# A change to a kernel

A Trainium2 kernel in raw Bass. Each change is traced through the code before it is run; then its result is given, and at the end why.

## The inputs

From the reference program:

~~~python
D_MODEL = 1024
BATCH = 1
SEQ = 1024
DEPTH = 1
MIX_WIDTH = D_MODEL
HG_HEADS = 4
HG_DK = 128
HG_DV = 128
HG_KEY_WIDTH = HG_HEADS * HG_DK
HG_VAL_WIDTH = HG_HEADS * HG_DV
HG_CHUNK = 64
ATT_HEADS = 8
ATT_KV_HEADS = 2
ATT_GROUP = ATT_HEADS // ATT_KV_HEADS
ATT_HD = 64
ATT_Q_WIDTH = ATT_HEADS * ATT_HD
ATT_KV_WIDTH = ATT_KV_HEADS * ATT_HD
WINDOW = 128
ATT_BLOCK = 128
HG_COLS = 2 * HG_KEY_WIDTH + 2 * HG_VAL_WIDTH
ATT_COLS = ATT_Q_WIDTH + 2 * ATT_KV_WIDTH
IN_COLS = HG_COLS + ATT_COLS
D_FF = 2816
CONV_W = 3
EPS = 1e-6
POOL_WINDOWS = (2, 4, 8, 16)
N_POOL_GROUPS = len(POOL_WINDOWS)
POOL_GROUP_DIM = D_MODEL // 8
POOL_W = N_POOL_GROUPS * POOL_GROUP_DIM
FOX_HEADS = 8
FOX_HEAD_DIM = 64
FOX_W = FOX_HEADS * FOX_HEAD_DIM
Q_BLOCK = 128
OFF_POOL = 0
OFF_Q = OFF_POOL + POOL_W
OFF_K = OFF_Q + FOX_W
OFF_V = OFF_K + FOX_W
OFF_F = OFF_V + FOX_W
OFF_GP = OFF_F + FOX_HEADS
OFF_GF = OFF_GP + D_MODEL
IN_W = OFF_GF + D_MODEL
N_MEM = 256
X_HEADS = 4
def setup_inputs(seed=0):
    out = dict(first_inputs(seed))
    for name, value in second_inputs(seed + 1).items():
        if name != "x":
            out[name + "_2"] = value
    return out
def setup_inputs(seed=0):
    import zlib
    import numpy as np
    out = dict(_drawn_inputs(seed))
    spreads = {}
    factors = {'b_attn': 3.208,
     'hg_norm_w': 4.715,
     'sinks': 8.0,
     'norm_ffn_w': 3.562,
     'conv_b': 4.933,
     'conv_b_2': 8.0}
    for name, (base, spread) in spreads.items():
        noise = np.random.default_rng([zlib.crc32(name.encode()), seed]).standard_normal(out[name].shape)
        drawn = base * np.exp(spread * noise) if base else spread * noise
        out[name] = __import__('jax').numpy.asarray(drawn.astype(out[name].dtype))
    for name, factor in factors.items():
        out[name] = (out[name] * factor).astype(out[name].dtype)
    return out
~~~

## The kernel

This version passes the check below. Parts that the changes do not touch are left out, as marked.

~~~python
from contextlib import ExitStack
import concourse.bass as bass
from concourse import mybir
F32 = mybir.dt.float32
F32R = mybir.dt.float32r
BF16 = mybir.dt.bfloat16
I32 = mybir.dt.int32
U8 = mybir.dt.uint8
ALU = mybir.AluOpType
ACT = mybir.ActivationFunctionType
AX = mybir.AxisListType
P = 128
# ... lines 13 to 23 left out
HG = 4
# ... lines 25 to 94 left out
def program(nc, a, out):
# ... lines 96 to 109 left out
    with ExitStack() as ctx:
# ... lines 111 to 127 left out
        SC = sb("SC", [P, 6144])
# ... lines 129 to 148 left out
        PS = ctx.enter_context(nc.psum_tensor("PS", [P, 8, HALF], F32))
# ... lines 150 to 159 left out
        zq1 = dram("zq1", (HG * P, T))
        zf1 = dram("zf1", (HG * P, T))
        zg1 = dram("zg1", (HG * P, T))
# ... lines 163 to 232 left out
        class Enter(Stage):
# ... lines 234 to 266 left out
            def scalar(self, act):
# ... lines 268 to 291 left out
                def rstd(g, j, n):
                    act.wait_ge(*self.sq(j + n))
                    act.activation(natural[:, 10 + j:10 + j + n], natural[:, j:j + n], ACT.Ln, bias=eps, scale=1.0 / D).then_inc(self.ln.sem, 1)
                    act.wait_ge(*self.ln(g + 1))
                    act.activation(natural[:, 20 + j:20 + j + n], natural[:, 10 + j:10 + j + n], ACT.Exp, scale=-0.5).then_inc(self.rs.sem, 1)
                    act.wait_ge(*self.rs(g + 1))
                act.wait_ge(consts_ready, N_CONSTS)
                for h in range(2):
# ... lines 300 to 303 left out
                    rstd(h, 4 * h, 4)
# ... lines 305 to 316 left out
                rstd(2, 8, 2)
# ... lines 318 to 419 left out
        class HalfNorm:
            def __init__(self, phases, banks, y=None, residual=None, store=False, on_tensor=()):
# ... lines 422 to 429 left out
                self.ln, self.rstd_ready = s("ln", n), s("rstd", own)
# ... lines 431 to 518 left out
            def root(self, act, h, p):
                act.wait_ge(*self.ln[h](p + 1))
                act.activation(self.rstd_at(h, p), self.buf(2, h), ACT.Exp, scale=-0.5).then_inc(self.rstd_ready[h].sem, 1)
# ... lines 522 to 525 left out
            def rstd(self, act, h, p):
                self.logarithm(act, h, p)
                self.root(act, h, p)
# ... lines 529 to 557 left out
            def renew_block(self, dve, b):
                at = slice(HALF + b * P, HALF + (b + 1) * P)
                x, t = XT[:, :, at], sc((0, 3)[b % 2] * T, T).rearrange("p (k n) -> p k n", n=P)
                rstd = PS[:, self.banks[1][0], b * P:(b + 1) * P].rearrange("p (o n) -> p o n", o=1).to_broadcast([P, KT, P])
# ... lines 562 to 566 left out
                dve.tensor_tensor(t, x, rstd, ALU.mult).then_inc(self.u_ready[1].sem, 1)
# ... lines 568 to 601 left out
        class Join(Stage):
# ... lines 603 to 612 left out
            def tile(self, pe, n):
# ... lines 614 to 619 left out
                if n == 0:
                    pe.wait_ge(*first.lo(1))
                    pe.wait_ge(*first.o_lo(HG - 1))
# ... lines 623 to 633 left out
            def scalar(self, act):
# ... lines 635 to 639 left out
                for n in range(2 * KT):
# ... lines 641 to 643 left out
                    if n == KT + 1:
                        norm.rstd(act, 0, 0)
                    if n >= KT + 2 and t < 6:
                        norm.high(act, 0, (2 * t - 4, 2 * t - 3))
                norm.rstd(act, 1, 0)
# ... lines 649 to 663 left out
        class FFN(Stage):
# ... lines 665 to 774 left out
            def scalar(self, act):
# ... lines 776 to 785 left out
                def ups(g, first=0, last=False):
                    for f in range(2):
# ... lines 788 to 795 left out
                        if last:
                            act.wait_ge(*self.u_full(self.n))
                        act.activation((self.lastH if last else self.AH)[:, f, :], self.p, ACT.Copy).then_inc(self.hi.sem, 1)
# ... lines 799 to 804 left out
                ups(FG - 1, last=True)
# ... lines 806 to 809 left out
                if self.second:
# ... lines 811 to 813 left out
                    for m in range(KT):
# ... lines 815 to 817 left out
                        if m == 1:
                            then.rstd(act, 0, 0)
                    then.rstd(act, 1, 0)
# ... lines 821 to 835 left out
            def vector(self, dve):
# ... lines 837 to 857 left out
                def ups(g, first=0, last=False):
                    free = self.y_free if first else self.ps_free
                    for f in range(2):
# ... lines 861 to 876 left out
                        aH_, aL_ = (self.lastH, self.lastL) if last else (self.AH, self.AL)
# ... lines 878 to 892 left out
                ups(FG - 1, last=True)
# ... lines 894 to 936 left out
        class First(Stage):
# ... lines 938 to 950 left out
            def setup(self):
# ... lines 952 to 971 left out
                self.sq, self.ss, self.l2, self.r2, self.n1, self.n2, self.hi, self.lo = (
                    s(x) for x in ("sq", "ss", "l2", "r2", "n1", "n2", "hi", "lo"))
# ... lines 974 to 1068 left out
            def head_step(self, pe, h, p):
# ... lines 1070 to 1100 left out
                if p == 4:
                    pe.wait_ge(*self.kc(h + 1))
                    pe.wait_ge(*self.v_loaded(h * 16 + 16))
                    if h:
                        pe.wait_ge(*self.n1(h))
# ... lines 1106 to 1119 left out
            def window(self, pe):
# ... lines 1121 to 1132 left out
                def turn(u):
                    k0, nk = self.window_keys(u % 8)
                    pe.wait_ge(*self.p_ready(2 * u + 2))
                    pe.wait_ge(*(self.pt_done(u) if u >= 1 else self.l2(HG)))
# ... lines 1137 to 1140 left out
                def values(u):
# ... lines 1142 to 1146 left out
                    pe.wait_ge(*(self.wo_lo(u - 1) if u >= 2 else self.n1(HG)))
# ... lines 1148 to 1152 left out
                for t in range(16 + 3):
                    if t < 16:
                        scores(t)
                    if t == 0:
                        self.sums(pe, HG - 1)
# ... lines 1158 to 1163 left out
            def tensor(self, pe):
# ... lines 1165 to 1171 left out
                for h in range(HG):
# ... lines 1173 to 1177 left out
            def scalar(self, act):
# ... lines 1179 to 1193 left out
                    for what, i, seg, pos in self.CHUNKS:
                        for part in range(self.parts(what)):
                            if n < self.AHEAD:
                                j = tile if tile < 4 else tile - 2
                                z = sc(j * T, T)
                            else:
                                j, z = 2 + tile % 2, aLf[:, tile % 2, :]
                            first = part % 2 == 0
                            if first and uses[j]:
                                act.wait_ge(*self.zst[j](uses[j]))
                            act.wait_ge(*self.q_full(n + 1))
                            o, ps = z[:, half(part % 2)], PS[:, n % 2, :]
                            f = 2 * i + part // 2
                            if what == "f":
                                e = act.activation(o, ps, ACT.Sigmoid)
                            elif what == "g":
                                e = act.activation(o, ps, ACT.Silu)
                            elif what == "q":
                                e = act.activation(o, ps, ACT.Copy, scale=HG_SCALE)
                            elif what == "a":
                                e = act.activation(o, ps, ACT.Identity, bias=prm[:, 0, battn + f:battn + f + 1])
                            elif what == "kv" and part < 2:
                                e = act.activation(o, ps, ACT.Identity, bias=pc("b_attn", 4))
                            else:
                                e = act.activation(o, ps, ACT.Copy)
                            e.then_inc(self.q_done.sem, 1)
                            n += 1
                            if what in ("mk", "mv") or not first:
                                act.wait_ge(*self.q_done(n))
                                rows = slice(f * P, (f + 1) * P)
                                vt = v1.rearrange("(t p) n -> p t n", p=P)
                                if what in ("f", "g", "q", "a"):
                                    store(j, {"f": zf1, "g": zg1, "q": zq1, "a": aq1}[what][rows, :], z, what + str(f))
                                elif what == "v":
                                    store(j, vt[:, 2 * part - 2:2 * part + 2, i * CH:(i + 1) * CH], z.rearrange("p (t n) -> p t n", t=4), f"v{i}{part // 2}")
                                elif what == "mk":
                                    store(j, mk[i * CH:(i + 1) * CH, :].rearrange("(f p) n -> p f n", p=P), o.rearrange("p (f n) -> p f n", f=2), "mk")
                                elif what == "mv":
                                    store(j, mv[:, i * CH:(i + 1) * CH].rearrange("(t p) n -> p t n", p=P), o.rearrange("p (t n) -> p t n", t=2), "mv")
                                elif part == 1:
                                    store(j, ak1[:, :], z, "k")
                                else:
                                    store(j, vt[:, :, 512:640], z.rearrange("p (t n) -> p t n", t=NBLK), "kv")
                                tile += 1
                            yield
                def load(dst, src, loaded, *names):
                    for name in names:
                        act.wait_ge(*stored[name])
                    act.dma_start(dst, src).then_inc(loaded.sem, 16)
                def load_rows(dst, src, h, loaded, what):
                    load(dst, src[h * P:(h + 1) * P, :], loaded, what + str(h))
                def load_values(h):
                    load(self.v.rearrange("p (c n) -> p c n", c=NBLK), v1.rearrange("(c p) n -> p c n", p=P)[:, :, h * P:(h + 1) * P],
                         self.v_loaded, f"v{h // 2}0", f"v{h // 2}1")
                def logarithm(h):
                    act.wait_ge(*self.fk(h * 2 + 1))
                    act.wait_ge(*(self.mr(h * LEVELS) if h else self.fk(2)))
                    act.activation(self.E[0], self.F if h else self.E[0], ACT.Ln).then_inc(self.lnf.sem, 1)
                evacuated = evacuations()
                for n in range(self.AHEAD):
                    if n == 1:
                        for k in range(KT):
                            act.wait_ge(*self.m_full(k + 1))
                            if k == 0:
                                act.wait_ge(*self.enter.stored[1](32))
                            act.activation(UM[0][:, k, :], self.memory_tile(k), ACT.Copy, scale=pc("mem_g_2", k)).then_inc(self.m_hi.sem, 1)
                    if n == 2:
                        load(self.KE, zf1[0:P, :], self.f_loaded, "f0")
                        load_rows(self.q, zq1, 0, self.q_loaded, "q")
                    if n == 4:
                        logarithm(0)
                    if n == 5:
                        for j in range(2):
                            act.wait_ge(*self.zst[j](uses[j]))
                        load_values(0)
                    next(evacuated)
                for j in range(2, 4):
                    act.wait_ge(*self.zst[j](uses[j]))
                def squares(h):
                    act.wait_ge(*self.oo(h + 1))
# ... lines 1274 to 1282 stand in the diff
                    def decay(l):
                        act.wait_ge(*self.dd(h * 14 + 2 * (l + 1)))
                        act.activation(self.E[l % 2], self.E[l % 2], ACT.Exp).then_inc(self.ex.sem, 1)
                    if p == 0:
                        if h:
                            squares(h - 1)
                            load_values(h)
                        decay(0)
                        act.wait_ge(*self.scan(h * 8 + 8))
                        act.activation(self.ends.rearrange("p (n t) -> p n t", t=1),
                                       self.b.rearrange("p (n t) -> p n t", n=NBLK)[:, :, P - 1:P], ACT.Exp).then_inc(self.e0.sem, 1)
                        act.activation(self.Q0, self.b, ACT.Exp).then_inc(self.e0.sem, 1)
                        act.wait_ge(*self.de(h + 1))
                        act.activation(self.KE, self.KE, ACT.Exp).then_inc(self.ee.sem, 1)
                    if p == 1:
                        decay(1)
                        if h + 1 < HG:
                            act.wait_ge(*self.fk(h * 2 + 2))
# ... lines 1301 to 1307 stand in the diff
                    if p == 4:
                        act.wait_ge(*self.tk(h + 1))
                        act.activation(self.KET, pair(1), ACT.Copy).then_inc(self.kc.sem, 1)
                        decay(4)
                    if p == 5:
                        if h:
                            act.wait_ge(*self.n2(h))
                            act.dma_start(o1[(h - 1) * P:h * P, :], self.o).then_inc(self.o_stored.sem, 16)
                        load_rows(self.g, zg1, h, self.g_loaded, "g")
                        decay(5)
                    if p == 6:
                        decay(6)
                    if p == 7 and h + 1 < HG:
                        act.wait_ge(*self.mr(h * LEVELS + LEVELS))
                        act.wait_ge(*self.q0(h + 1))
                        load_rows(self.q, zq1, h + 1, self.q_loaded, "q")
                    if h == HG - 1:
                        if p == 6:
                            load_queries(0)
                        if p == 7:
                            act.wait_ge(*self.kv(HG))
                            load_keys(0)
                            load_keys(1)
                        if p == 8:
                            act.wait_ge(*self.mr(HG * LEVELS))
                            act.wait_ge(*self.q0(HG))
                            load_queries(1)
                            load_queries(2)
                def load_queries(t):
                    load(self.wQ[t], aq1[t * P:(t + 1) * P, :], self.w_loaded[t // 2], f"a{t}")
                def load_keys(g):
                    for r in range(2):
                        load(self.wK[g][r * 64:(r + 1) * 64, :], ak1[g * 64:(g + 1) * 64, :], self.w_loaded[g], "k")
                for h in range(HG):
                    for p in range(self.STEPS):
                        head_step(h, p)
                        if p == 8 and h + 1 < HG:
                            logarithm(h + 1)
                        if p:
                            next(evacuated)
                last = HG - 1
# ... lines 1349 to 1355 stand in the diff
                    nm, den = self.columns(1, u), self.columns(3, u)
                    act.activation(self.columns(2, u), self.columns(2, u), ACT.Exp).then_inc(self.es.sem, 1)
                    for i in range(4):
                        x = self.wP[u % 3][:, i * CH:i * CH + nk * P]
                        e = act.activation(x, x, ACT.Exp, bias=nm[:, i:i + 1], scale=0.125, accum_out=den[:, i:i + 1])
                    e.then_inc(self.e_done.sem, 1)
                def turned(u):
                    n = self.window_keys(u % 8)[1] * HALF
                    act.wait_ge(*self.pt_full(u + 1))
                    if u >= 2:
                        act.wait_ge(*self.wo_full(u - 1))
                    act.activation(sc((3 + u % 2) * T, n), pair(1)[:, 0:n], ACT.Copy).then_inc(self.pt_done.sem, 1)
                def high(u):
                    g, b = u // 8, u % 8
                    act.wait_ge(*self.wo_full(u + 1))
                    act.activation(UH[:, 4 + 2 * g:6 + 2 * g, b * P:(b + 1) * P], PS[:, 6 + u % 2, 0:CH].rearrange("p (t n) -> p t n", t=2),
                                   ACT.Copy).then_inc(self.wo_hi.sem, 1)
                for t in range(16 + 4):
                    if 0 <= t - 4 < 16:
                        high(t - 4)
                    if 0 <= t - 2 < 16:
                        turned(t - 2)
                    if t < 16:
                        probs(t)
                    if t in self.HEADS_AT:
# ... lines 1381 to 1389 stand in the diff
                return sm[:, what * 8 + (u % 2) * 4:what * 8 + (u % 2) * 4 + 4]
            def vector(self, dve):
                for k in range(KT):
                    dve.wait_ge(*self.m_hi(k + 1))
                    dve.scalar_tensor_tensor(out=UM[1][:, k, :], in0=self.memory_tile(k), scalar=pc("mem_g_2", k), in1=UM[0][:, k, :].bitcast(F32),
                                             op0=ALU.mult, op1=ALU.subtract).then_inc(self.m_lo.sem, 1)
                def halves(t, m):
                    v = t.rearrange("p (n h m) -> p n h m", h=2, m=m)
                    return v[:, :, 0, :], v[:, :, 1, :]
                def normed(h):
                    dve.wait_ge(*self.r2(h + 1))
                    dve.scalar_tensor_tensor(out=self.o, in0=pair(3), scalar=pc("hg_norm_w"), in1=self.R,
                                             op0=ALU.mult, op1=ALU.mult).then_inc(self.n1.sem, 1)
                def gated(h):
                    dve.wait_ge(*self.n1(h + 1))
                    dve.wait_ge(*self.g_loaded(h * 16 + 16))
                    dve.tensor_tensor(self.o, self.o, self.g, ALU.mult).then_inc(self.n2.sem, 1)
                def head_step(h, p):
                    def exponents(l):
                        m = 64 >> l
                        b0, b1 = halves(self.b, m)
                        e0, e1 = halves(self.E[l % 2], m)
                        ref = b0[:, :, m - 1:m].to_broadcast([P, T // (2 * m), m])
                        if l >= 2:
                            dve.wait_ge(*self.mr(h * LEVELS + (l - 1)))
                        dve.tensor_tensor(e0, ref, b0, ALU.subtract).then_inc(self.dd.sem, 1)
                        dve.tensor_tensor(e1, b1, ref, ALU.subtract).then_inc(self.dd.sem, 1)
                    def decayed(l):
                        m = 64 >> l
                        e0, e1 = halves(self.E[l % 2], m)
                        m0, m1 = halves(self.M[l % 2], m)
                        k0, _ = halves(self.k, m)
                        _, q1 = halves(self.q, m)
                        dve.wait_ge(*self.ex(h * LEVELS + (l + 1)))
                        if l >= 2:
                            dve.wait_ge(*self.pl(h * 8 + l))
                        dve.tensor_tensor(m0, k0, e0, ALU.mult)
                        dve.tensor_tensor(m1, q1, e1, ALU.mult).then_inc(self.mr.sem, 1)
                    def placed(l):
                        m = 64 >> l
                        g = P // (2 * m)
                        dve.wait_ge(*self.pl(h * 8 + (l + 2)))
                        dve.wait_ge(*self.pr(h * 8 + (l + 1)))
                        mask = lvl[:, 6 - l:7 - l, :].rearrange("p o (g h m) -> p o g h m", h=2, m=m)[:, :, :, 1, :]
                        st = self.ST.rearrange("p (n g h m) -> p n g h m", n=NBLK, h=2, m=m)[:, :, :, 1, :]
                        dve.copy_predicated(st, mask.to_broadcast([P, NBLK, g, m]),
                                            self.level[l % 2].rearrange("p (n g m) -> p n g m", n=NBLK, m=m)).then_inc(self.pr.sem, 1)
                    if p == 0:
                        dve.wait_ge(*self.f_loaded(h * 16 + 16))
                        if h:
                            dve.wait_ge(*self.mr(h * LEVELS))
                        F = self.F if h else self.E[0]
                        dve.tensor_scalar(F, self.f if h else self.KE, omlb[:, h:h + 1], lb[:, h:h + 1], ALU.mult, ALU.add).then_inc(self.fk.sem, 1)
                        dve.wait_ge(*self.fk(h * 2 + 1))
                        dve.tensor_scalar(self.k, F, -1.0, 1.0, ALU.mult, ALU.add).then_inc(self.fk.sem, 1)
                        dve.wait_ge(*self.fk(h * 2 + 2))
                        dve.wait_ge(*self.lnf(h + 1))
                        for n in range(NBLK):
                            s = slice(n * P, (n + 1) * P)
                            dve.tensor_tensor_scan(self.b[:, s], ones[:], self.E[0][:, s], 0.0, ALU.mult, ALU.add).then_inc(self.scan.sem, 1)
                        dve.wait_ge(*self.scan(h * 8 + 8))
                        exponents(0)
                        bc = self.b.rearrange("p (n t) -> p n t", n=NBLK)
                        dve.tensor_tensor(self.KE.rearrange("p (n t) -> p n t", n=NBLK),
                                          bc[:, :, P - 1:P].to_broadcast([P, NBLK, P]), bc, ALU.subtract).then_inc(self.de.sem, 1)
                        if h == 0:
                            dve.wait_ge(*self.v_loaded(16))
                        exponents(1)
                    if p == 1:
                        dve.wait_ge(*self.pl(h * 8 + 1))
                        if h:
                            dve.wait_ge(*self.oo(h))
                        dve.tensor_tensor(self.ST.rearrange("p (n t) -> p n t", n=NBLK),
                                          pair(1).rearrange("p (n t) -> p n t", n=NBLK),
                                          ident[:].rearrange("p (o t) -> p o t", o=1).to_broadcast([P, NBLK, P]), ALU.mult).then_inc(self.pr.sem, 1)
                        if h == 0:
                            dve.wait_ge(*self.q_loaded(16))
                    if 1 <= p <= LEVELS:
                        decayed(p - 1)
                    if 2 <= p:
                        placed(p - 2)
                    if p == 2:
                        dve.wait_ge(*self.ee(h + 1))
                        dve.tensor_tensor(self.KE, self.k, self.KE, ALU.mult).then_inc(self.ke.sem, 1)
                        dve.wait_ge(*self.e0(h * 2 + 2))
                        dve.tensor_tensor(self.Q0, self.q, self.Q0, ALU.mult).then_inc(self.q0.sem, 1)
                    if p == 3 and h:
                        normed(h - 1)
                    if p == 4 and h:
                        gated(h - 1)
                    if 1 <= p <= 5:
                        exponents(p + 1)
                    if p == 7:
                        dve.wait_ge(*self.kv(h + 1))
                        for n in range(NBLK - 1):
                            s0, s1 = slice(n * P, (n + 1) * P), slice((n + 1) * P, (n + 2) * P)
                            if n == 0:
                                dve.tensor_copy(self.S[:, s1], pair(3)[:, s0]).then_inc(self.st.sem, 1)
                            else:
                                dve.wait_ge(*self.st(h * 7 + n))
                                dve.scalar_tensor_tensor(out=self.S[:, s1], in0=self.S[:, s0], scalar=self.ends[:, n:n + 1],
                                                         in1=pair(3)[:, s0], op0=ALU.mult, op1=ALU.add).then_inc(self.st.sem, 1)
                for h in range(HG):
                    for p in range(self.STEPS):
                        head_step(h, p)
                band = bmask[:, 0:2, :].rearrange("p a n -> p (a n)")
                def maximum(u):
                    g = u // 8
                    nk = self.window_keys(u % 8)[1]
                    mx, nm, es = self.columns(0, u), self.columns(1, u), self.columns(2, u)
                    dve.wait_ge(*self.s_full(u + 1))
                    if u >= 3:
                        dve.wait_ge(*self.pt_full(u - 2))
                    for i in range(4):
                        m = dve.tensor_tensor_reduce(out=self.wP[u % 3][:, i * CH:i * CH + nk * P], in0=pair(2 * (u % 2))[:, i * CH:i * CH + nk * P],
                                                     in1=band[:, (2 - nk) * P:2 * P], scale=1.0, scalar=-3.0e38, op0=ALU.add, op1=ALU.max,
                                                     accum_out=mx[:, i:i + 1])
                    m.then_inc(self.mx.sem, 1)
                    dve.wait_ge(*self.mx(u + 1))
                    def by_parity(t):
                        return t[:, 4 * g:4 * g + 4].rearrange("p (t r) -> p r t", r=2)
                    def pairs(t):
                        return t.rearrange("p (r t) -> p r t", r=2)
                    dve.scalar_tensor_tensor(out=pairs(nm), in0=pairs(mx), scalar=-0.125, in1=by_parity(nsink), op0=ALU.mult, op1=ALU.min)\
                       .then_inc(self.inv.sem, 1)
                    dve.wait_ge(*self.inv(2 * u + 1 if u == 0 else 2 * u))
                    dve.tensor_tensor(pairs(es), pairs(nm), by_parity(psink), ALU.add).then_inc(self.m_ready.sem, 1)
                def divide(u):
                    nk = self.window_keys(u % 8)[1]
                    es, den = self.columns(2, u), self.columns(3, u)
                    dve.wait_ge(*self.e_done(u + 1))
                    dve.tensor_tensor(den, den, es, ALU.add).then_inc(self.p_ready.sem, 1)
                    dve.wait_ge(*self.p_ready(2 * u + 1))
                    dve.reciprocal(den, den).then_inc(self.inv.sem, 1)
                    dve.wait_ge(*self.inv(2 * u + 3 if u < 15 else 32))
                    for i in range(4):
                        x = self.wP[u % 3][:, i * CH:i * CH + nk * P]
                        d = dve.tensor_scalar(x, x, den[:, i:i + 1], None, ALU.mult)
                    d.then_inc(self.p_ready.sem, 1)
                def low(u):
                    g, b = u // 8, u % 8
                    dve.wait_ge(*self.wo_hi(u + 1))
                    t = UL[:, 4 + 2 * g:6 + 2 * g, b * P:(b + 1) * P]
                    dve.tensor_tensor(t, PS[:, 6 + u % 2, 0:CH].rearrange("p (t n) -> p t n", t=2),
                                      UH[:, 4 + 2 * g:6 + 2 * g, b * P:(b + 1) * P].bitcast(F32), ALU.subtract).then_inc(self.wo_lo.sem, 1)
                last = HG - 1
# ... lines 1536 to 1547 stand in the diff
                        low(t - 4)
                    if t - 1 in self.HEADS_AT:
                        h = self.HEADS_AT.index(t - 1)
                        dve.wait_ge(*self.o_hi(h + 1))
                        dve.tensor_tensor(UL[:, h, :], ULf[:, h, :], UH[:, h, :].bitcast(F32), ALU.subtract).then_inc(self.o_lo.sem, 1)
        class Second(Stage):
            follows = True
            ORDER = 4 * (7, 1, 6, 2, 5, 3, 4, 0)
            GATES = (("in2_g0", 0), ("in2_g0", 1), ("in2_g1", 0), ("in2_g1", 1), ("in2_g2", 0), ("in2_g2", 1), ("in2_g3", 0), ("in2_g3", 1))
            AHEAD = 3
            UNITS = 32
            N_GATES = 32
            def __init__(self, name, norm):
                self.norm = norm
                super().__init__(name)
            def setup(self):
                c = counter
                self.p_full, self.p_done = c("project_full", 4), c("project_z_done", 4)
                self.q_full, self.q_done = c("projecttokens_full", 26), c("projecttokens_free", 24)
                self.x_done = c("forget_free", 2)
                self.g_full, self.g_done = c("forget_full", self.N_GATES), c("project_free", self.N_GATES)
                self.zst = [c(f"project_z_stored{j}", 16 * uses) for j, uses in enumerate((2 + 16, 2 + 16, 2, 2))]
                release("in2_pool", 0, self.p_full, 2, 0)
                release("in2_pool", 1, self.p_full, 4, 0)
                release("in2_f", 0, self.q_full, 2, 0)
                for n, (seg, pos) in enumerate((("in2_q", 0), ("in2_q", 1), ("in2_k", 0), ("in2_k", 1), ("in2_v", 0), ("in2_v", 1))):
                    release(seg, pos, self.q_full, 2 + 4 * n + 4, 0)
                for n, (seg, pos) in enumerate(self.GATES):
                    release(seg, pos, self.g_full, 4 * n + 4, 0)
                self.w_loaded, self.pool_steps, self.pooled = c("pooling_loaded", 16), c("pooling_v", 28), c("pooling_pooled", 4)
                self.m_full, self.m_done, self.m_stored = c("pooling_full", 4), c("pooling_hi", 4), [c(f"pooling_stored{j}", 32) for j in range(2)]
                self.f_act, self.f_dve, self.f_stored = c("forget_a1", 3), c("forget_x", 4), c("forget_st", 16)
                self.loaded = [c(f"attend_loaded{j}", 128) for j in range(2)]
                n = self.UNITS
                self.s_full, self.mx, self.m_ready, self.e_done = c("attend_s_full", n), c("attend_mx", n), c("attend_m_ready", n), c("attend_exp_done", n)
                self.inv, self.p_ready = c("attend_inv", n), c("attend_den", n)
                self.pieces = [(self.blocks(u) + 3) // 4 for u in range(n)]
                self.before = [sum(self.pieces[:u]) for u in range(n + 1)]
                self.even = [sum((p + 1) // 2 for p in self.pieces[:u]) for u in range(n + 1)]
                self.odd = [sum(p // 2 for p in self.pieces[:u]) for u in range(n + 1)]
                self.pt_full = c("attend_pt_full", self.before[n])
                self.pt_act, self.pt_dve = c("attend_pt_copied", self.even[n]), c("attend_o_free", self.odd[n])
                self.o_full, self.o_done = c("attend_o_full", n), c("turnheads_full", n)
                self.o_stored = [c(f"second_o_stored{j}", 16 * n // 4) for j in range(4)]
                self.turned_loaded, self.hi, self.lo = [c(f"second_loaded{j}", 16) for j in range(3)], c("turnheads_hi", 8), c("turnheads_free", 8)
                def x(j):
                    return XTf[:, j * T:(j + 1) * T]
                self.u = [(aHf, aLf)[g // 2][:, g % 2, :] for g in range(4)]
                self.pool_w = XTf[:, 0:HALF]
                self.mixed = [x(1), x(2)]
                self.z = [x(4 + j) for j in range(4)]
                self.Q, self.K = [x(0), x(4)], [x(1), x(5)]
                self.bias = [[x(2), x(3)], [x(6), x(7)]]
                self.V = [t[:].rearrange("p a (b n) -> p (a b) n", n=HALF) for t in (aHf, aLf)]
                self.P_end, self.PT0 = 20 * P, 20 * P
                self.gz = [sc(36 * P + j * HALF, HALF) for j in range(2)]
                self.ob = [sc(44 * P + j * P, P) for j in range(4)]
            def blocks(self, u):
                return 2 * (self.ORDER[u] + 1)
            def probs(self, u, r):
                n = self.blocks(u) * P // 2
                at = 0 if u % 2 == 0 else self.P_end - 2 * n
                return sc(at + r * n, n)
            def probs_block(self, u, i):
                n = self.blocks(u)
                at = 0 if u % 2 == 0 else self.P_end - n * P
                return sc(at + i * P, P)
            def piece(self, u, i):
                n = min(4, self.blocks(u) - 4 * i) * P
                return n, sc(self.PT0 + 4 * i * P, n)
            def columns(self, what, u):
                at = what * 8 + (u % 4) * 2
                return sm[:, at:at + 2]
            def head(self, pe):
                norm = self.norm
                for h in range(2):
                    for pos in range(2):
                        slot = segments["in2_pool"][1][pos][0]
                        if h == 0:
                            pe.wait_ge(w_ready[slot], use("in2_pool", pos, 0) + 2)
# ... lines 1628 to 2047 left out
        class Chain(Stage):
# ... lines 2049 to 2233 left out
            def scalar(self, act):
# ... lines 2235 to 2246 left out
                for n in range(2 * KT):
                    h, t = n // KT, n % KT
                    if n == KT:
                        norm.rstd(act, 0, 0)
# ... lines 2251 to 2260 left out
                norm.rstd(act, 0, 1)
                norm.rstd(act, 1, 0)
# ... lines 2263 to 2285 left out
                for s in range(19):
                    if 5 <= s < 17 and s % 2 == 1:
                        turned((s - 3) // 2)
                    if s == 15:
                        joined.root(act, 0, 0)
# ... lines 2291 to 2302 left out
                    if s == 5:
                        norm.rstd(act, 1, 1)
# ... lines 2305 to 2311 left out
                joined.rstd(act, 0, 1)
# ... lines 2313 to 2320 left out
                joined.root(act, 1, 0)
                joined.squares(act, 1, 1, range(KT))
                joined.keep(act, 1)
                joined.rstd(act, 1, 1)
# ... lines 2325 to 2605 left out
~~~

## The check

Each version is built for the chip and then run in the instruction-level simulator with its race detector on. The run must end, and the outputs must be finite and agree with the reference within bounds. A version can fail by a data race, a semaphore race, a deadlock, NaN or inf, wrong values, a read of memory that it has not written, or a refusal by the build. The simulator fills memory that was never written with NaN and refuses most reads of bytes that still belong to an earlier tile.

## Change 1, to the kernel above

~~~diff
--- before.py
+++ after.py
@@ -1274,9 +1274,10 @@
                     if h:
                         act.wait_ge(*self.o_stored(16 * h))
                     act.activation(self.o, pair(3), ACT.Square).then_inc(self.sq.sem, 1)
-                def rstd(h):
+                def log_of_sums(h):
                     act.wait_ge(*self.ss(h + 1))
                     act.activation(self.R, pair(1), ACT.Ln, bias=eps, scale=1.0 / P).then_inc(self.l2.sem, 1)
+                def root(h):
                     act.wait_ge(*self.l2(h + 1))
                     act.activation(self.R, self.R, ACT.Exp, scale=-0.5).then_inc(self.r2.sem, 1)
                 def head_step(h, p):
@@ -1301,7 +1302,8 @@
                             load_rows(self.f, zf1, h + 1, self.f_loaded, "f")
                     if p == 2:
                         if h:
-                            rstd(h - 1)
+                            log_of_sums(h - 1)
+                        root(h - 1)
                         decay(2)
                     if p == 3:
                         decay(3)
@@ -1349,7 +1351,6 @@
                 squares(last)
                 load_queries(3)
                 load(self.wV.rearrange("p (c n) -> p c n", c=NBLK), v1.rearrange("(c p) n -> p c n", p=P)[:, :, 512:640], self.wV_loaded, "kv")
-                rstd(last)
                 def probs(u):
                     nk = self.window_keys(u % 8)[1]
                     act.wait_ge(*self.m_ready(u + 1))
@@ -1381,9 +1382,13 @@
                         h = self.HEADS_AT.index(t)
                         act.wait_ge(*self.o_loaded(16))
                         act.activation(UH[:, h, :], ULf[:, h, :], ACT.Copy).then_inc(self.o_hi.sem, 1)
-                    if t == 0:
+                    if t == 1:
+                        root(last)
+                    if t == 4:
                         act.wait_ge(*self.n2(HG))
                         act.activation(UH[:, last, :], self.o, ACT.Copy).then_inc(self.hi.sem, 1)
+                    if t == 0:
+                        log_of_sums(last)
                         act.wait_ge(*self.o_stored(16 * last))
                         act.dma_start(ULf[:, 0:last, :], o1.rearrange("(k p) t -> p k t", p=P)).then_inc(self.o_loaded.sem, 16)
             def columns(self, what, u):
@@ -1536,12 +1541,13 @@
                 for t in range(16 + 4):
                     if t < 16:
                         maximum(t)
-                    if t == 0:
-                        normed(last)
-                        gated(last)
                     if 0 <= t - 1 < 16:
                         divide(t - 1)
-                    if t == 1:
+                    if t == 2:
+                        normed(last)
+                    if t == 3:
+                        gated(last)
+                    if t == 5:
                         dve.wait_ge(*self.hi(1))
                         dve.tensor_tensor(UL[:, last, :], self.o, UH[:, last, :].bitcast(F32), ALU.subtract).then_inc(self.lo.sem, 1)
                     if 0 <= t - 4 < 16:
~~~

### Trace

1. Diff, hunk by hunk.
   - Scalar `rstd(h)` is split. `log_of_sums(h)` waits `ss(h + 1)`, reads `pair(1)`, writes `self.R` and increments `l2`. `root(h)` waits `l2(h + 1)`, rewrites `self.R` and increments `r2`.
   - Scalar `head_step`, `p == 2`: `log_of_sums(h - 1)` is under `if h:`, while `root(h - 1)` stands outside it.
   - `rstd(last)` before `probs` is removed.
   - Scalar window loop: `log_of_sums(last)` after `probs(0)`, `root(last)` after `probs(1)`, and the `UH[:, last, :]` copy (`n2`, `hi`) at t = 4. The `o1` load stays at t = 0.
   - Vector window loop: `normed(last)` moves to t = 2, `gated(last)` to t = 3 and the `UL[:, last, :]` subtract to t = 5, all after `divide(t - 1)`.

2. Split helpers. The Exp still waits for the Ln through `l2(h + 1)`. Operands are unchanged: Ln reads PSUM and writes SBUF, Exp is SBUF to SBUF. Both are legal on ScalarE.

3. Is `root` called the right number of times? Scalar `head_step(h, 2)` runs for h = 0, 1, 2, 3.
   - h = 0: `if h:` is false, no Ln. `root(-1)` runs: wait `l2(0)`, Exp on `R` in place, `r2` to 1.
   - h = 1: Ln for head 0 (`l2` 1), `root(0)`, `r2` to 2.
   - h = 2: `root(1)`, `r2` to 3.
   - h = 3: `root(2)`, `r2` to 4.
   - window t = 1: `root(3)`, `r2` to 5.

   There are five increments for four heads, so each head's increment is numbered one too high.

4. What does the h = 0 Exp read? No printed line writes `R` before this Exp. The placement of `self.R` is in omitted lines 974 to 1068, so whether those bytes are unwritten, hold finished data of an earlier stage, or are shared with a live buffer cannot be told. How `counter` treats an argument of 0 or a fifth increment is also in omitted code. The wait target is presumably zero increments, which holds at once. This stays an open risk of a bad read, without a decision.

5. Who waits on `r2`? `normed(h)`: `dve.wait_ge(*self.r2(h + 1))`, then `in1=self.R`. For head 0 it runs at h = 1, p = 3. `r2(1)` was met by the stray Exp during h = 0, so this wait no longer shows that `root(0)` ended. Does another wait cover it? At p = 3 the vector engine first runs `decayed(2)`, with `ex(1 * 7 + 3)` = `ex(10)`. That increment comes from `decay(2)` of h = 1, which ScalarE issues directly after `root(0)`. The Trainium skill's PSUM page gives the ScalarE queue as strict FIFO, and the Exp of `decay(2)` sits behind the Exp of `root(0)`. Completion in that order is an inference from FIFO execution, but it makes heads 0, 1 and 2 plausible survivors. The same `ex` wait repeats as `ex(17)` and `ex(24)` for heads 1 and 2.

6. Head 3. `normed(3)` waits `r2(4)`. The fourth increment is `root(2)`, issued at h = 3, p = 2, long before the window. The wait passes immediately. Vector order up to it: `maximum(0)`; `maximum(1)`, `divide(0)`; `maximum(2)`, `divide(1)`; `normed(3)`.
   - `maximum(2)` waits `s_full(3)`, a TensorE event. The printed PE lines place `sums(pe, HG - 1)` at t = 0, after `scores(0)`; they show no wait on `r2` or on the last root.
   - `divide(1)` waits `e_done(2)`, incremented by the last Exp of `probs(1)`. On ScalarE at t = 1 the order is `probs(1)`, then `root(last)`. Thus `e_done(2)` belongs to an Exp issued before `root(last)` and does not show that `root(last)` ended.
   - `maximum(2)` has no `pt_full` wait, since u < 3.

   Nothing printed orders the `normed(3)` read of `R` after `root(3)` writes it. Nothing orders it before that write either: `root(3)` waits only `l2(4)`.

7. Could `pt_full` or `pt_done` close the gap? `turned(0)` is at ScalarE t = 2, behind `root(last)`, and its `pt_done` would carry the order. The first vector wait on that side is `pt_full(1)` in `maximum(3)`, after `normed(3)` in program order, and `pt_full(1)` comes from TensorE after `p_ready(2)` and `l2(HG)`. `l2(4)` is the Ln, not the root. So the suspicion leads to a failure: ScalarE's Exp write of `R` and VectorE's read of `R` are unordered. If VectorE wins, it uses the logarithm instead of the reciprocal root, and head 3's output is wrong too.

8. Other hazards of `normed(3)`. It overwrites `self.o`, which TensorE reads in `sums`. `s_full(3)` comes from `scores(2)`, issued after `sums`, and the Trainium skill's TensorE page says matmuls start and complete in program order. The `o` overwrite is covered.

9. Bank `pair(1)`. TensorE's `turn(0)` writes it after `l2(HG)`, which the Ln at scalar t = 0 raises, so that Ln read is finished. `values(0)` and `values(1)` write banks 6 and 7 after `n1(HG)`, raised by `normed(3)` at vector t = 2. Both guards hold.

10. Deadlock in the new order? `log_of_sums(last)` needs `ss(4)` from the PE at t = 0, which needs `squares(last)`, issued earlier. `turn(0)` needs `p_ready(2)` from vector t = 1 and `l2(4)` from scalar t = 0. `high(0)` at scalar t = 4 needs `wo_full(1)`, from values gated by vector t = 2. `hi` at scalar t = 4 needs `n2(4)` from vector t = 3, and vector t = 5 needs `hi(1)`. No cycle appears. The placing of `turn` and `values` in the PE loop is in omitted lines 1158 to 1163.

11. `gated(3)` waits `n1(4)`, and the copy to `UH` waits `n2(4)`; those counts are unshifted. Whether `R` or `self.o` overlaps `sc(3 * T, ...)` or the `wP` buffers during the longer life is not shown.

12. Weighing. The dedented `root(h - 1)` adds a stray Exp and shifts `r2` by one. The h = 0 read of `R` comes earlier in time, but its nature depends on hidden placement; the memory is heavily reused, so it may well hold old finite data. The missing order on `R` between `root(3)` and `normed(3)` follows from printed lines on every schedule. The forecast is a data race reported on `R`, with an unwritten or NaN read of `R` at head 0 as the chief alternative.

Verdict before the run: it fails with a data race (chance of passing: 3 in 100).

### Result

The version failed with a data race.

~~~text
RaceCondition: Single-core race (core 0)
READ(SC) without proper synchronization with prior op WRITE(SC) which is Activation instruction #240, but this READ is only synchronized with Activation instructions through #239.
Prior Instruction I-11903 : ACT Activation wait:S[hgrn_l2]>=4 out=[dt.float32@SC_set+4096:[[6144, 128], [1, 1024]]] in=[dt.float32@SC_set+4096:[[6144, 128], [1, 1024]], 0, -0.5, 0] func=ActivationFunctionType.Exp  update:S[hgrn_r2]++1
Current Instruction I-14466 : DVE TensorScalarPtr wait:S[hgrn_r2]>=4 out=[dt.float32@XT_set+6144:[[8192, 128], [1, 1024]]] in=[dt.float32@PS_set+3072:[[4096, 128], [1, 1024]], dt.float32@prm_set+92:[[512, 128], [1, 1]], dt.float32@SC_set+4096:[[6144, 128], [1, 1024]]] op0=AluOpType.mult reverse0=False op1=AluOpType.mult reverse1=False apply_transpose=False is_tensor_scalar_addr=False is_scalar_tensor_tensor=True is_tensor_tensor_scan=False negate_second_output=False  update:S[hgrn_n1]++1
~~~

## Trying a fix

Steps 3, 6 and 7 found it: I-14466, `normed(3)`, passes `hgrn_r2` >= 4 without `root(3)`, I-11903, on `SC` 4096. `root(h - 1)` belongs under `if h:`. Column 4096 is also `sc(4 * T, n)`, so `turned(1)` must wait for `n1(HG)`, after the delayed read.

~~~diff
--- before.py
+++ after.py
@@ -1304,5 +1304,5 @@
                         if h:
                             log_of_sums(h - 1)
-                        root(h - 1)
+                            root(h - 1)
                         decay(2)
                     if p == 3:
@@ -1364,4 +1364,6 @@
                     n = self.window_keys(u % 8)[1] * HALF
                     act.wait_ge(*self.pt_full(u + 1))
+                    if u == 1:
+                        act.wait_ge(*self.n1(HG))
                     if u >= 2:
                         act.wait_ge(*self.wo_full(u - 1))
~~~

Four roots now give four increments, so `r2(4)` means `root(3)`. The new wait at scalar t = 3 needs only vector t = 2, whose `e_done(2)` and `r2(4)` come from scalar t = 1, so no cycle appears. The remaining risk is the longer life of `self.o` and `self.g` beside hidden window buffers; a pass is likely. Chance of passing: 77 in 100.

The patched version passed the check.

The run confirms that the two hunks together pass; the patched version was not run on a chip. The indent cures the reported fault and keeps the whole change. The wait in `turned(1)` was not tested alone: "must wait" guesses at lines 1158 to 1163, which place `turn(1)` before or after `values(0)`; if after, the wait of `values(0)` for `n1(HG)` already holds `turned(1)` back. The argument that no cycle appears left out one wait of vector t = 2: `maximum(2)` there also waits for TensorE's `s_full(3)`.

## Why change 1 failed

The rule, from the code and the message: a count orders two engines only if it cannot be met before the increment that is meant. Before the change `rstd(h - 1)` stood whole under `if h:`, and `normed(last)` preceded `divide(0)` and `divide(1)`, so `p_ready` held `turned(1)` back.

A chip can be harmed: the Trainium skill's overview calls unsynchronised access a real hazard. Which side wins there is not run.

The trace in hindsight. The forecast was right. Steps 3, 6 and 7 decided it, and they hold. Step 5 inferred completion from FIFO. Step 4's read of `R` at h = 0 rested on left-out lines; it was not the reported failure, and the patched version does not have that stray Exp.

Step 11 left open whether `R` overlaps `sc(3 * T, ...)`. The message places `R` at column 4096, the target of `turned(1)` instead. That is a possible second hazard which the trace did not reach, and the patched version excludes it with `n1(HG)`.

To carry over. When a guarded helper is split in two, count each half's increments per loop trip against every consumer's wait number. When a consumer moves later, also look for the next writer of each buffer it reads and the wait that holds that writer back.
